# A change to a kernel

A Trainium2 kernel in raw Bass. Each change is traced through the code before it is run; then its result is given, and at the end why.

## The inputs

From the reference program:

~~~python
D_MODEL = 1024
BATCH = 1
SEQ = 1024
DEPTH = 2
DEC_BATCH = 8
DEC_SEQ = 8
PAST_LEN = 1024
PAGE_SIZE = 128
RWKV_HEADS = 12
RWKV_HS = 64
W_RWKV = RWKV_HEADS * RWKV_HS
LORA_W = 64
LORA_A = 64
LORA_V = 32
LNX_EPS = 64e-5
SHIFT_FIRST = 3 * W_RWKV + LORA_W + LORA_A
SHIFT_REST = SHIFT_FIRST + LORA_V
DIFF_HEADS = 6
DIFF_HD = 64
W_DIFF = DIFF_HEADS * 2 * DIFF_HD
MEM_TOKENS = 256
MEM_HEADS = 4
MEM_HD = 64
W_MEM = MEM_HEADS * MEM_HD
MIX = W_RWKV + W_MEM
ROPE_THETA = 10000.0
Q_BLOCK = 128
NORM_EPS = 1e-6
NEG_INF = -1e30
kernel_name = "yoco_rwkv7_diffattn_mem_decoder_step"
~~~

The reference program's inputs, by name, type and shape:

~~~text
x_prompt: float32 [1, 1024, 1024]
x_sample: float32 [8, 8, 1024]
mem_prompt: float32 [1, 256, 1024]
state_wkv: float32 [1, 8, 12, 64, 64]
state_shift: float32 [1, 8, 1024]
cache_k: float32 [80, 128, 6, 2, 64]
cache_v: float32 [80, 128, 6, 128]
cache_mem_k: float32 [2, 8, 256, 4, 64]
cache_mem_v: float32 [2, 8, 256, 4, 64]
page_table: int32 [8, 8]
norm_g: float32 [2, 1024]
a_w_in_first: float32 [1024, 3712]
a_mu_first: float32 [2432]
a_w_in_rest: float32 [0, 1024, 3744]
a_mu_rest: float32 [0, 2464]
a_w0: float32 [1, 768]
a_w_up: float32 [1, 64, 768]
a_a0: float32 [1, 768]
a_a_up: float32 [1, 64, 768]
a_v0: float32 [0, 768]
a_v_up: float32 [0, 32, 768]
a_k_k: float32 [1, 768]
a_k_a: float32 [1, 768]
a_r_k: float32 [1, 768]
a_lnx_g: float32 [1, 768]
a_lnx_b: float32 [1, 768]
kv_norm_g: float32 [1024]
kv_w: float32 [1024, 1536]
kv_k_g: float32 [64]
b_w_in: float32 [1, 1024, 2048]
b_q_g: float32 [1, 64]
b_lam: float32 [1, 4, 64]
b_subln_g: float32 [1, 128]
mem_norm_g: float32 [2, 1024]
mem_w_kv: float32 [2, 1024, 512]
mem_k_g: float32 [2, 64]
mem_q_g: float32 [2, 64]
w_out: float32 [2, 1024, 1024]
~~~

## The kernel

This version passes the check below. Parts that the changes do not touch are left out, as marked.

~~~python
import math
from contextlib import ExitStack
import numpy as np
import concourse.bass as bass
from concourse import mybir
F32 = mybir.dt.float32
I32 = mybir.dt.int32
ALU = mybir.AluOpType
ACT = mybir.ActivationFunctionType
X = mybir.AxisListType.X
P = 128
D = 1024
KC = D // P
SEQ = 1024
NT = SEQ // P
B = 8
TS = 8
NS = B * TS
TT = SEQ + NS
TX = TT + B
NTILE = NT + 1
# ... lines 22 to 25 left out
DH = 6
PAGES = 8
MEMT = 256
# ... lines 29 to 35 left out
def rows_of(n):
    return P if n < NT else NS
def make_constants():
    t = np.arange(P)
    parts, at = {}, 0
# ... lines 41 to 46 left out
        parts[name] = (at, a.shape[1])
# ... lines 48 to 52 left out
    early = at
# ... lines 54 to 77 left out
    half = 32
# ... lines 79 to 86 left out
    cuts = [0, early, late, at]
# ... lines 88 to 102 left out
for _name, _w in (("lnx_g", 768), ("lnx_b", 768), ("k_g", 64), ("q_g", 64), ("subln", 128), ("lam", 256),
# ... lines 104 to 108 left out
class Chain:
    def __init__(self, eng, sem):
        self.eng, self.sem, self.n = eng, sem, 0
    def __call__(self, ins):
        self.n += 1
        ins.then_inc(self.sem, 1)
# ... lines 115 to 121 stand in the diff
    def __enter__(self):
        self.ctx = ExitStack()
        self.signals = []
        return self
    def __exit__(self, *a):
        self.ctx.__exit__(*a)
        if a[0] is None:
            self.nc.clear_and_free_semaphores(self.signals)
            self.nc.all_engine_barrier()
    def sb(self, name, shape, dt=F32):
        return self.ctx.enter_context(self.nc.sbuf_tensor(f"{self.name}_{name}", shape, dt))
    def sem(self, name):
        if "stored" in name:
            return STORE_SIGNALS[f"{self.name}_{name}"]
        self.signals.append(self.nc.alloc_semaphore(f"{self.name}_{name}"))
        return self.signals[-1]
    def sems(self, names):
        return [self.sem(x) for x in names.split()]
    def block(self):
        return self.ctx.enter_context(self.nc.Block())
def bcast(ap, shape):
    return ap.broadcast_to(shape)
def load_tensors(nc, name, pairs, fills=()):
    with Stage(nc, name) as st:
        loaded, filled = st.sems("loaded filled")
        block = st.block()
        @block.sync
        def _(sp):
            for dst, src in pairs:
                sp.dma_start(dst, src).then_inc(loaded, 16)
            sp.wait_ge(loaded, 16 * len(pairs))
        if fills:
            @block.vector
            def _(dve):
                for dst, value in fills:
                    nc.vector.memset(dst, value).then_inc(filled, 1)
# ... lines 158 to 169 left out
def project(pe, wide, base, w, xT, width=TX, k_outer=False):
# ... lines 171 to 175 left out
def front(nc, i, mem, base, vecs, eps, masks, rows, x_sb, xT, wide, bank, omu, lora, up, rw_w, mkT, mv, spare, spare2, out_k, out_v, shifts):
    FIRST = 5
    GROUPED = [range(0, FIRST), range(FIRST, NTILE)]
    with Stage(nc, "front") as st:
# ... lines 180 to 197 left out
        x_loaded = [st.sem(f"x_loaded{n}") for n in range(NTILE)]
        w_loaded = [st.sem(f"w_loaded{layer}") for layer in range(2)]
# ... lines 200 to 207 left out
        block = st.block()
        last = NS + B
        ident = const_view([base], "ident")
# ... lines 211 to 302 left out
        def _(act):
# ... lines 304 to 314 left out
            def out(n):
                act.wait_ge(turned, 2 * n + 1)
                c = last if n == NT else P
                nc.scalar.copy(xT[:, 0:4, n * P:n * P + c],
                               ring(2 * n).rearrange("p (k t) -> p k t", k=4)[:, :, 0:c]).then_inc(act_out, 1)
# ... lines 320 to 355 left out
            for j, (a, b) in enumerate(COLS):
                ps, mu = wide[:, LEAD + a:LEAD + b], vec(vecs, "mu", 18)
                act.wait_ge(lora_mm, j + 1)
                if j < 2:
                    ins = nc.scalar.activation(prev[:, 1 + a:1 + b], ps, ACT.Copy, scale=mu)
                else:
                    nc.scalar.activation(prev[:, 1 + a:1 + SEQ], ps[:, 0:SEQ - a], ACT.Copy, scale=mu)
                    nc.scalar.activation(prev_s[:, :, 1:TS + 1], ps[:, SEQ - a:TT - a].rearrange("p (b t) -> p b t", b=B), ACT.Copy, scale=mu)
                    ins = nc.scalar.activation(prev_s[:, :, 0], ps[:, TT - a:TX - a], ACT.Copy, scale=mu)
# ... lines 365 to 374 left out
        def _(pool):
            pool.wait_ge(mxg0_ready, 1)
            nc.gpsimd.tensor_tensor(mxT[:, :, :], mxT[:, :, :], bcast(vec(vecs, "memg1").unsqueeze(2), [P, KC, MEMT]),
                                    ALU.mult).then_inc(mxg1_ready, 1)
        @block.vector
        def _(dve):
# ... lines 381 to 385 left out
            def out(n):
                dve.wait_ge(turned, 2 * n + 2)
                c = last if n == NT else P
                nc.vector.tensor_copy(xT[:, 4:8, n * P:n * P + c],
                                      ring(2 * n + 1).rearrange("p (k t) -> p k t", k=4)[:, :, 0:c]).then_inc(dve_out, 1)
            def sums(layer):
# ... lines 392 to 436 left out
            for j, (a, b) in enumerate(COLS):
# ... lines 438 to 440 left out
                ins = nc.vector.scalar_tensor_tensor(out=lora[:, a:e], in0=ps[:, 0:e - a], scalar=omu_, in1=prev[:, a:e], op0=ALU.mult,
                                                     op1=ALU.add)
                if j == 2:
                    ins = nc.vector.scalar_tensor_tensor(out=lora[:, SEQ:TT].rearrange("p (b t) -> p b t", b=B),
# ... lines 445 to 447 left out
CH = 64
NCHUNK = TT // CH
NPC = NCHUNK - 1
# ... lines 451 to 475 left out
def rwkv_pairs(nc, w_in, state_d, new_state_p, new_state_s, const, vecs, rows, omu, xT, wide, bank, lora, up, w, mq, y_m, y_last, y_d):
    ident = const_view(const, "ident")
# ... lines 478 to 480 left out
    half = [slice(0, HS), slice(HS, P)]
    with Stage(nc, "rwkv") as st:
# ... lines 483 to 494 left out
        mm_ = st.sb("mm", [P, NCHUNK, CH])
# ... lines 496 to 514 left out
        w_loaded = [st.sem(f"w_loaded{i}") for i in range(2)]
# ... lines 516 to 527 left out
        block = st.block()
# ... lines 529 to 533 left out
        JOBS = "KRVG"
# ... lines 535 to 605 left out
        def _(pe):
            def turned(out, src, d):
# ... lines 608 to 618 left out
            def projection_part(q, x):
# ... lines 620 to 624 left out
                if kind in JOBS:
                    load = JOBS.index(kind)
# ... lines 627 to 981 left out
        def _(dve):
# ... lines 983 to 1090 left out
            for p in range(PAIRS):
# ... lines 1092 to 1128 left out
                for n in range(NPC):
# ... lines 1130 to 1147 left out
                    if n == 6:
                        dve.wait_ge(sas_mm, p + 1)
                        link(nc.vector.tensor_copy(sas_sb[:, :], bank[:, 2, HS:2 * HS]))
                        for c, t in ((0, sas_sb[:, :]), (1, v_tok[:, NPC, :])):
                            ins = nc.vector.tensor_tensor(expd[:, c, :, :], bcast(own_seq.unsqueeze(2), [P, B, HS]),
# ... lines 1153 to 1169 left out
def gates_and_queries(nc, name, w_d, chunks, xT, gain, vecs, mq_g, const, wide, mqT, gates):
    JOBS = [("q", 0), ("q", 1), ("g", 0), ("s", 0), ("s", 1), ("g", 1)]
    with Stage(nc, name) as st:
        w = st.sb("w", [P, 4, KC, P])
        sq = st.sb("sq", [P, 2, TT])
        w_loaded = [st.sem(f"w_loaded{i}") for i in range(4)]
        gained, ready, q_read, s_read, g_read, tanh_ready, sq_ready, rn_ready, done = st.sems(
            "gained ready q_read s_read g_read tanh_ready sq_ready rn_ready done")
        block = st.block()
# ... lines 1179 to 1181 left out
        def _(sp):
            for j, c in enumerate(chunks):
                sp.dma_start(w[:, j, :, :].rearrange("p k c -> p (k c)"), w_d[c]).then_inc(w_loaded[j], 16)
        @block.gpsimd
        def _(pool):
            for j in range(len(chunks)):
                pool.wait_ge(w_loaded[j], 16)
                nc.gpsimd.tensor_tensor(w[:, j], w[:, j], bcast(gain.unsqueeze(2), [P, KC, P]), ALU.mult).then_inc(gained, 1)
# ... lines 1190 to 1240 left out
class FirstSums:
    def __init__(self, nc, w_d, w, ys, y_d, y_r, h, h_load, bank):
        self.nc, self.w_d, self.w, self.ys, self.y_d, self.y_r, self.h, self.h_load, self.bank = nc, w_d, w, ys, y_d, y_r, h, h_load, bank
        self.units = [(half, n) for half in range(2) for n in range(NTILE)]
        self.parts = [(u, k) for u in range(len(self.units)) for k in range(len(ys))]
        blocks = 84
        cuts = [p * blocks // (3 * NT) for p in range(3 * NT + 1)] + [88, 93, 102, len(self.parts)]
        self.share = [range(cuts[p], cuts[p + 1]) for p in range(POINTS)]
    def begin(self, st):
        self.w_loaded = [st.sem(f"w_loaded{half}") for half in range(2)]
        self.y_loaded = [st.sem(f"y_loaded{part}") for part in range(2)]
        self.h_loaded = [st.sem(f"h_loaded{n}") for n in range(NTILE)]
        self.unit_mm, self.added = st.sems("unit_mm added")
    def loads(self, sp):
        nk = len(self.ys)
        w_src = self.w_d.rearrange("p (k c) -> p k c", k=KC)
        def rows_in(n):
            r = rows_of(n)
            src = self.h_load[1] if n == NT else self.h_load[0][n * P:(n + 1) * P, :]
# ... lines 1260 to 1274 left out
    def pe(self, pe, point):
        for x in self.share[point]:
            u, k = self.parts[x]
            half, n = self.units[u]
            r = rows_of(n)
            if k == 0:
                pe.wait_ge(self.w_loaded[half], 16)
                pe.wait_ge(self.y_loaded[n >= 4], 16)
                if u >= 2:
                    pe.wait_ge(self.added, u - 1)
            mm = pe.matmul(self.bank[0:r, 5 + 2 * (u % 2), :], self.ys[k][:, n * P:n * P + r],
                           self.w[:, k, half * 512:(half + 1) * 512], start=(k == 0), stop=(k == len(self.ys) - 1))
            if k == len(self.ys) - 1:
                mm.then_inc(self.unit_mm, 1)
    def act(self, act, point):
        pass
    def dve(self, dve, point):
        for x in self.share[point]:
            u, k = self.parts[x]
            if k < len(self.ys) - 1:
                continue
            half, n = self.units[u]
            r = rows_of(n)
            dve.wait_ge(self.unit_mm, u + 1)
            dve.wait_ge(self.h_loaded[n], 16)
            hh = self.h[0:r, n, half * 512:(half + 1) * 512]
            self.nc.vector.tensor_tensor(hh, hh, self.bank[0:r, 5 + 2 * (u % 2), :], ALU.add).then_inc(self.added, 1)
class PromptGates:
    def __init__(self, nc, w_d, chunks, w, gain, xT, gates, bank):
        self.nc, self.w_d, self.chunks, self.w, self.gain, self.xT, self.gates, self.bank = nc, w_d, chunks, w, gain, xT, gates, bank
        last = len(chunks) - 2
        self.units = [(c, j) for c in range(last) for j in range(3)] + [(c, j) for j in range(3) for c in (last, last + 1)]
        self.parts = [(u, k) for u in range(len(self.units)) for k in range(KC)]
        cuts = [p * len(self.parts) // (3 * NT) for p in range(3 * NT + 1)] + [len(self.parts)] * 4
        self.share = [range(cuts[p], cuts[p + 1]) for p in range(POINTS)]
# ... lines 1310 to 1314 left out
    def begin(self, st):
        self.w_loaded = [st.sem(f"w_loaded{n}") for n in range(2)]
        self.gained, self.unit_mm, self.tanh_ready, self.read = st.sems("gained unit_mm tanh_ready read")
# ... lines 1318 to 1331 left out
    def pe(self, pe, point):
        for x in self.share[point]:
            u, k = self.parts[x]
            c, a, b, out = self.piece(u)
            if k == 0:
                pe.wait_ge(self.gained, c + 1)
                if u >= 2:
                    pe.wait_ge(self.read, u - 1)
            mm = pe.matmul(out, self.w[:, c % 2, k, :], self.xT[:, k, a:b], start=(k == 0), stop=(k == KC - 1))
            if k == KC - 1:
                mm.then_inc(self.unit_mm, 1)
# ... lines 1343 to 1349 left out
    def dve(self, dve, point):
        for x in self.share[point]:
            u, k = self.parts[x]
            if k == KC - 1:
                c, a, b, ps = self.piece(u)
                g = self.gates[c][:, a:b]
                dve.wait_ge(self.tanh_ready, u + 1)
                self.nc.vector.scalar_tensor_tensor(out=g, in0=g, scalar=1.0, in1=ps, op0=ALU.add, op1=ALU.mult).then_inc(self.read, 1)
def memory_attention(nc, name, layer, mqT, mkT, mv, cmk, cmv, gates, const, ones, bank, between, scratch=None, ahead=()):
    ident = const_view(const, "ident")
    SC = HS ** -0.5
    with Stage(nc, name) as st:
# ... lines 1362 to 1385 left out
        block = st.block()
        @block.sync
        def _(sp):
            between.loads(sp)
            between.before_keys(sp)
            for c in range(2):
                sp.dma_start(kn[:, :, c, :], cmk[layer][:, c * P:(c + 1) * P, :].rearrange("b p d -> p b d")).then_inc(k_loaded, 16)
            between.before_values(sp)
            for c in range(2):
                sp.dma_start(vn[:, :, c, :], cmv[layer][:, c * P:(c + 1) * P, :].rearrange("b p d -> p b d")).then_inc(v_loaded, 16)
            for dst, src in ahead:
                sp.dma_start(dst, src).then_inc(ahead_loaded, 16)
            if ahead:
                sp.wait_ge(ahead_loaded, 16 * len(ahead))
        @block.gpsimd
        def _(pool):
            between.pool(pool)
        @block.tensor
        def _(pe):
# ... lines 1405 to 1425 left out
            for n in range(NT):
# ... lines 1427 to 1430 left out
                for part in range(2):
                    if 2 * n + part >= 1:
                        pe.wait_ge(pT_ready, 2 * n + part)
                    for i in range(4):
                        hh = 2 * part + i // 2
# ... lines 1436 to 1488 left out
        def _(act):
# ... lines 1490 to 1492 left out
            def exps(n):
# ... lines 1494 to 1496 left out
                for i in range(4):
                    ins = nc.scalar.activation(pr[:, n % 2, i, :], bank[:, 2 * (n % 2) + i // 2, (i % 2) * MEMT:(i % 2 + 1) * MEMT],
# ... lines 1499 to 1521 left out
        def _(dve):
# ... lines 1523 to 1561 left out
            for i in range(2):
                ins = nc.vector.tensor_scalar(dg[:, i * P:(i + 1) * P], ident[:, :], mxT[:, i:i + 1], None, ALU.mult)
# ... lines 1564 to 1581 left out
def weights_in(scratch):
    return scratch[:, :, :].rearrange("p k t -> p (k t)")[:, 0:KC * D].rearrange("p (k c) -> p k c", k=KC)
def last_sums_and_norm(nc, name, w, ys, h, xT, bank, ident, h_store):
# ... lines 1585 to 1587 left out
    with Stage(nc, name) as st:
# ... lines 1589 to 1592 left out
        cleared, unit_mm, added, rstd_ready, xn_ready, turned, act_out, dve_out, act_chain, stored = st.sems(
            "cleared unit_mm added rstd_ready xn_ready turned act_out dve_out act_chain stored")
        block = st.block()
# ... lines 1596 to 1598 left out
        def _(pool):
            for m, n in enumerate(ORDER):
                r = rows_of(n)
                pool.wait_ge(added, 2 * m + 2)
                pool.dma_start(h_store[1] if n == NT else h_store[0][n * P:(n + 1) * P, :], h[0:r, n, :]).then_inc(stored, 16)
            pool.wait_ge(stored, 16 * NTILE)
        @block.tensor
        def _(pe):
            def products(tiles):
                for n in tiles:
                    r = rows_of(n)
                    for half in range(2):
                        j = 2 * AT[n] + half
                        if j >= 4:
                            pe.wait_ge(added, j - 3)
# ... lines 1614 to 1616 left out
                        mm.then_inc(unit_mm, 1)
            def turns(tiles):
                for n in tiles:
                    m, r = AT[n], rows_of(n)
                    pe.wait_ge(xn_ready, m + 1)
                    for half in range(2):
# ... lines 1623 to 1627 left out
                        mm.then_inc(turned, 1)
# ... lines 1629 to 1634 left out
        def _(act):
            link = Chain(act, act_chain)
            def roots(tiles):
                for n in tiles:
                    m, r = AT[n], rows_of(n)
                    act.wait_ge(added, 2 * m + 2)
# ... lines 1641 to 1644 left out
            def out(tiles):
                for n in tiles:
                    m, r = AT[n], rows_of(n)
                    act.wait_ge(turned, 2 * m + 1)
                    nc.scalar.copy(xT[:, 0:4, n * P:n * P + r], ring(2 * m).rearrange("p (k t) -> p k t", k=4)[:, :, 0:r]).then_inc(act_out, 1)
# ... lines 1650 to 1656 left out
        def _(dve):
            def adds(tiles):
                for n in tiles:
                    r = rows_of(n)
                    for half in range(2):
                        j = 2 * AT[n] + half
                        dve.wait_ge(unit_mm, j + 1)
                        hh = h[0:r, n, half * 512:(half + 1) * 512]
                        nc.vector.tensor_tensor(hh, hh, bank[0:r, j % 4, :], ALU.add).then_inc(added, 1)
            def scales(g):
                dve.wait_ge(rstd_ready, g + 1)
                for n in GROUPED[g]:
                    m, r = AT[n], rows_of(n)
                    if m >= 3:
                        dve.wait_ge(turned, 2 * m - 4)
                    nc.vector.tensor_scalar(scaled[0:r, m % 3, :], h[0:r, n, :], rstd[0:r, m:m + 1], None, ALU.mult).then_inc(xn_ready, 1)
            def out(tiles):
                for n in tiles:
                    m, r = AT[n], rows_of(n)
                    dve.wait_ge(turned, 2 * m + 2)
                    nc.vector.tensor_copy(xT[:, 4:8, n * P:n * P + r],
                                          ring(2 * m + 1).rearrange("p (k t) -> p k t", k=4)[:, :, 0:r]).then_inc(dve_out, 1)
            nc.vector.memset(ss[:, :], 1.0).then_inc(cleared, 1)
            adds(GROUPED[0])
            for g in range(1, len(GROUPED)):
                adds(GROUPED[g])
                scales(g - 1)
# ... lines 1684 to 1731 stand in the diff
        w = st.sb("w", [P, 2, KC, W])
        raw = st.sb("raw", [P, NTILE, W])
        rot = st.sb("rot", [P, NTILE, W])
        sq = st.sb("sq", [P, 2, W])
        ss = st.sb("ss", [P, NTILE * 6])
        w_loaded = [st.sem(f"w_loaded{i}") for i in range(2)]
        (gained, mm_done, raw_ready, sq_ready, ss_ready, rs_ready, rot_ready, turned, turned_out, v_ready, k_stored,
         v_stored, zeroed, dve_chain, act_chain) = st.sems(
            "gained mm_done raw_ready sq_ready ss_ready rs_ready rot_ready turned turned_out v_ready k_stored "
            "v_stored zeroed dve_chain act_chain")
        block = st.block()
# ... lines 1743 to 1745 left out
        def _(sp):
            for i, (kind, half) in enumerate(GRP):
                src = q_w[half] if kind == "q" else kv_w[half + 2 * (kind == "v")]
                if i >= 2:
                    sp.wait_ge(mm_done, NTILE * (i - 1))
                sp.dma_start(w[:, i % 2, :, :].rearrange("p k c -> p (k c)"), src).then_inc(w_loaded[i % 2], 16)
        @block.gpsimd
        def _(pool):
            def gained_weights(i):
                kind = GRP[i][0]
                g = vec(vecs, "bg" if kind == "q" else "kvg")
                pool.wait_ge(w_loaded[i % 2], 16 * (i // 2 + 1))
# ... lines 1758 to 1760 left out
            for i, (kind, half) in enumerate(GRP):
                if i + 1 < len(GRP):
                    gained_weights(i + 1)
                for n in range(NTILE):
                    r = rows_of(n)
                    if kind == "v":
                        dst = v_out[1] if n == NT else v_out[0][n * P:(n + 1) * P, :]
                        pool.wait_ge(v_ready, NTILE * nv + n + 1)
                        pool.dma_start(dst[:, half * W:(half + 1) * W], V[0:r, n, half * W:(half + 1) * W]).then_inc(v_stored, 16)
                    elif kind == "k":
                        dst = k_out[1] if n == NT else k_out[0][n * P:(n + 1) * P, :]
                        if n == 0:
                            pool.wait_ge(rot_ready, nk + 1)
                        pool.dma_start(dst[:, half * W:(half + 1) * W], rot[0:r, n, :]).then_inc(k_stored, 16)
# ... lines 1775 to 1779 left out
        def _(pe):
            nn = 0
            def turn(g):
                pe.wait_ge(rot_ready, g + 1)
                for n in range(NTILE):
# ... lines 1785 to 1790 left out
                    mm.then_inc(turned, 1)
            for i in range(len(GRP)):
                pe.wait_ge(gained, i + 1)
                for n in range(NTILE):
# ... lines 1795 to 1801 left out
                    mm.then_inc(mm_done, 1)
# ... lines 1803 to 1807 left out
        def _(act):
            link = Chain(act, act_chain)
            nn = nv = 0
            def turn_out(g):
                dst, half = ((KT, 0), (KT, 1), (QT, 0), (QT, 1))[g]
# ... lines 1813 to 1882 left out
        block = st.block()
        lv = row(rows2, "lam").rearrange("p (a b d) -> p a b d", a=2, b=2)
        @block.vector
        def _(dve):
            link = Chain(dve, chain)
            link(nc.vector.tensor_tensor(prod[:, :, :], lv[:, :, 0, :], lv[:, :, 1, :], ALU.mult))
            nc.vector.tensor_reduce(two[:, :], prod[:, :, :], X, ALU.add).then_inc(summed, 1)
            dve.wait_ge(exp_ready, 1)
            link(nc.vector.tensor_tensor(lam[:, :], two[:, 1:2], two[:, 0:1], ALU.subtract))
            link(nc.vector.tensor_scalar(lam[:, :], lam[:, :], -LAM_INIT, None, ALU.add))
            link(nc.vector.tensor_scalar(subs[:, :], row(rows2, "subln"), 1.0 - LAM_INIT, None, ALU.mult))
        @block.scalar
        def _(act):
            act.wait_ge(summed, 1)
            nc.scalar.activation(two[:, :], two[:, :], ACT.Exp).then_inc(exp_ready, 1)
def prompt_attention(nc, KT, QT, V, lam, causal, ident, wide, bank, scratch):
# ... lines 1899 to 1902 left out
    with Stage(nc, "attn") as st:
# ... lines 1904 to 1913 left out
        block = st.block()
# ... lines 1915 to 1980 left out
        def _(act):
# ... lines 1982 to 1988 left out
            def out_small(m):
                h, i = small(m)
                act.wait_ge(os_mm, m + 1)
                nc.scalar.activation(QT[:, h, i * P:(i + 1) * P], bank[:, 7, 0:P], ACT.Copy, scale=invs[:, m % 2, 0:1]).then_inc(os_out, 1)
            exps(0, True)
            for m in range(M):
# ... lines 1995 to 2003 left out
                nc.scalar.activation(QT[:, h, i * P:(i + 1) * P], bank[:, 7, 0:P], ACT.Copy, scale=invb[:, m % 2, 0:1]).then_inc(ob_out, 1)
# ... lines 2005 to 2009 left out
        def _(pool):
            link = Chain(pool, pool_chain)
            def combine(p, ratio):
                link(nc.gpsimd.tensor_scalar(p[:, 1, :], p[:, 1, :], ratio[:, 0:1], None, ALU.mult))
                return nc.gpsimd.tensor_tensor(p[:, 0, :], p[:, 0, :], p[:, 1, :], ALU.add)
            for m in range(M):
                pool.wait_ge(ratiob_ready, m + 1)
                combine(prob_big(m)[:, :, 512:width(big(m))], ratiob).then_inc(rest_ready, 1)
                pool.wait_ge(ratios_ready, m + 1)
                combine(prob_small(m)[:, :, 0:width(small(m))], ratios).then_inc(small_ready, 1)
        @block.vector
        def _(dve):
# ... lines 2022 to 2035 left out
            for m in range(M):
# ... lines 2037 to 2040 left out
                nc.vector.scalar_tensor_tensor(out=p[:, 0, :], in0=p[:, 1, :], scalar=ratiob[:, 0:1], in1=p[:, 0, :], op0=ALU.mult,
                                               op1=ALU.add).then_inc(first_ready, 1)
                dve.wait_ge(exps_ready, 2 * m + 2)
                ratio_of(lss[:, m % 2, :], invs[:, m % 2, :], ratios).then_inc(ratios_ready, 1)
                if m + 1 < M:
                    maxima(m + 1, True)
                L = width(big(m))
                dve.wait_ge(rest_turned, m + 1)
# ... lines 2049 to 2061 stand in the diff
        def _(act):
            link = Chain(act, act_chain)
            for h in range(DH):
                if h >= 2:
                    act.wait_ge(ss_ready, h - 1)
                nc.scalar.activation(sq[:, h % 2, :, :], o(h), ACT.Square).then_inc(sq_ready, 1)
            act.wait_ge(ss_ready, DH)
            link(nc.scalar.activation(ss[:, :], ss[:, :], ACT.Ln, scale=1.0 / P, bias=eps_tile(nc)[:, 0:1]))
            nc.scalar.activation(ss[:, :], ss[:, :], ACT.Exp, scale=-0.5).then_inc(rs_ready, 1)
        @block.vector
        def _(dve):
            link = Chain(dve, dve_chain)
            def gated(j):
                h, half = divmod(j, 2)
                dve.wait_ge(turned, j + 1)
                y = gates[:, h, half * 512:(half + 1) * 512]
                nc.vector.scalar_tensor_tensor(out=y, in0=bank[:, j % 8, :], scalar=0.5, in1=y, op0=ALU.mult,
                                               op1=ALU.mult).then_inc(y_ready, 1)
            for h in range(DH):
                dve.wait_ge(sq_ready, h + 1)
                nc.vector.tensor_reduce(ss[:, h * NT:(h + 1) * NT], sq[:, h % 2, :, :], X, ALU.add).then_inc(ss_ready, 1)
            dve.wait_ge(rs_ready, 1)
            for h in range(DH):
                link(nc.vector.tensor_tensor(o(h), o(h), bcast(ss[:, h * NT:(h + 1) * NT].unsqueeze(2), [P, NT, P]), ALU.mult))
                nc.vector.tensor_tensor(o(h), o(h), bcast(subs[:, :].unsqueeze(1), [P, NT, P]), ALU.mult).then_inc(on_ready, 1)
# ... lines 2087 to 2089 left out
            gated(2 * DH - 2)
            gated(2 * DH - 1)
        @block.tensor
        def _(pe):
            for j in range(2 * DH):
                h, half = divmod(j, 2)
                pe.wait_ge(on_ready, h + 1)
                if j >= 8:
                    pe.wait_ge(y_ready, j - 7)
                for i in range(4):
# ... lines 2100 to 2106 stand in the diff
    QG = 32
    WC = 4 * TS
    flat = scratch[:, :, :].rearrange("p k t -> p (k t)")
    KR, VR = 6, 10
    NPG = B * PAGES
    isc, join, own8 = (const_view(const, x) for x in ("isc", "join", "own8"))
    with Stage(nc, "samp") as st:
# ... lines 2114 to 2116 left out
        probs = flat[0:R, at + 1536:at + 1536 + PAGES * P]
# ... lines 2118 to 2120 left out
        weights = spare[:, :, :].rearrange("p k t -> p (k t)")[:, 0:(PAGES + 1) * DH * WC].rearrange("p (g h x) -> p g h x", g=PAGES + 1, h=DH)
        queries = flat[:, at + 2560:at + 2560 + 2 * DH * QG].rearrange("p (r g j z x) -> p r g j z x", r=2, g=2, j=H3, z=2)
        new_probs = st.sb("new_probs", [R, NS])
        joined = st.sb("joined", [R, W])
        mx = st.sb("mx", [R, 2])
        ls = st.sb("ls", [R, 2])
        coef = st.sb("coef", [R, 1])
        ss = st.sb("ss", [P, 4])
        pages = st.sb("pages", [1, NPG], I32)
# ... lines 2130 to 2138 stand in the diff
        w_of = bank[:, 6, 0:(PAGES + 1) * W].rearrange("p (g h t) -> p g h t", g=PAGES + 1, h=DH)
        out_of = bank[:, 2, :]
        @block.sync
        def _(sp):
            sp.dma_start(pages[:, :], pages_d).then_inc(pages_loaded, 16)
            sp.wait_ge(pages_loaded, 16)
            for g in range(NPG):
                page = sp.value_load(pages[0:1, g:g + 1], min_val=0, max_val=cache_k.shape[0] - 1)
# ... lines 2147 to 2152 stand in the diff
            for g in range(NPG):
                page = pool.value_load(pages[0:1, g:g + 1], min_val=0, max_val=cache_k.shape[0] - 1)
                if g >= VR:
                    pool.wait_ge(v_used, g - VR + 1)
                pool.dma_start(vp[:, g % VR, :], cache_v[bass.ds(page, 1), :, :].rearrange("a p c -> p (a c)")).then_inc(v_loaded[g % VR], 16)
        @block.tensor
        def _(pe):
            def turn(j):
# ... lines 2161 to 2165 left out
                for i in range(H3):
                    mm = pe.transpose(bank[:, 4 + half, i * P:(i + 1) * P], kp[:, g % KR, (H3 * half + i) * P:(H3 * half + i + 1) * P],
                                      ident[:, :])
                mm.then_inc(turned, 1)
# ... lines 2170 to 2190 left out
            def turn_weights(b):
                pe.wait_ge(join_ready, b + 1)
                for pg in range(PAGES):
                    pe.matmul(bank[:, 6, pg * W:(pg + 1) * W], probs[:, pg * P:(pg + 1) * P], joined[:, :], start=True, stop=True)
                pe.matmul(bank[0:NS, 6, PAGES * W:(PAGES + 1) * W], new_probs[:, :], joined[:, :], start=True, stop=True).then_inc(w_mm, 1)
            def values(b):
                def out(h):
                    at = (h // 4 * 2 + b // 4) * P
                    return out_of[h % 4 * WC:(h % 4 + 1) * WC, at:at + P]
                pe.wait_ge(w_ready, b + 1)
                for pg in range(PAGES):
                    g = b * PAGES + pg
                    pe.wait_ge(v_loaded[g % VR], 16 * (g // VR + 1))
                    for h in range(DH):
                        mm = pe.matmul(out(h), weights[:, pg, h, :], vp[:, g % VR, h * P:(h + 1) * P], start=False, stop=False)
                    mm.then_inc(v_used, 1)
                for h in range(DH):
# ... lines 2208 to 2214 stand in the diff
                    turn(2 * g)
# ... lines 2216 to 2221 stand in the diff
                    values(b - 1)
                turn_weights(b)
            values(B - 1)
            pe.wait_ge(o_ready, 1)
# ... lines 2226 to 2231 stand in the diff
            for b in range(B):
                for pg in range(PAGES):
                    g = b * PAGES + pg
                    act.wait_ge(turned, 2 * g + 1)
                    if g >= 2:
# ... lines 2237 to 2243 left out
            nc.scalar.activation(squares, out_of, ACT.Square).then_inc(sq_ready, 1)
            act.wait_ge(ss_ready, 1)
            link(nc.scalar.activation(ss[:, :], ss[:, :], ACT.Ln, scale=1.0 / P, bias=eps_tile(nc)[:, 0:1]))
            nc.scalar.activation(ss[:, :], ss[:, :], ACT.Exp, scale=-0.5).then_inc(rs_ready, 1)
        @block.vector
        def _(dve):
# ... lines 2250 to 2253 left out
            link(nc.vector.scalar_tensor_tensor(out=coef[:, :], in0=isc[0:R, 1:2], scalar=lam[0:R, 0:1], in1=isc[0:R, 0:1],
                                                op0=ALU.mult, op1=ALU.add))
            def fill_queries(b):
                for c in range(2):
                    d = slice(c * HS, (c + 1) * HS)
                    for g in range(2):
                        link(nc.vector.tensor_copy(queries[d, b % 2, g, :, g, c * TS:(c + 1) * TS],
                                                   QT[d, H3 * g:H3 * (g + 1), SEQ + b * TS:SEQ + (b + 1) * TS]))
                dve.sem_inc(q_ready, 1)
            fill_queries(0)
            for b in range(B):
                before = slice((b - 1) * TS, b * TS)
                for pg in range(PAGES):
                    g = b * PAGES + pg
                    dve.wait_ge(turned, 2 * g + 2)
# ... lines 2269 to 2274 stand in the diff
                link(nc.vector.tensor_tensor(new_of, new_of, own8[0:R, :], ALU.add))
                nc.vector.tensor_reduce(mx[:, 0:1], scores_of, X, ALU.max)
                link(nc.vector.tensor_reduce(mx[:, 1:2], new_of, X, ALU.max))
                if b >= 1:
                    link(nc.vector.memset(new_probs[:, before], 0.0))
                link(nc.vector.tensor_tensor(mx[:, 0:1], mx[:, 0:1], mx[:, 1:2], ALU.max))
                nc.vector.tensor_scalar(mx[:, 0:1], mx[:, 0:1], -1.0, None, ALU.mult).then_inc(mx_ready, 1)
                dve.wait_ge(exp_ready, b + 1)
                link(nc.vector.tensor_tensor(ls[:, 0:1], ls[:, 0:1], ls[:, 1:2], ALU.add))
# ... lines 2284 to 2286 left out
                if b >= 1:
                    dve.wait_ge(o_mm, b)
                    nc.vector.memset(weights[:, :, :, (b - 1) % 4 * TS:((b - 1) % 4 + 1) * TS], 0.0)
                dve.wait_ge(w_mm, b + 1)
                mine = slice(b % 4 * TS, (b % 4 + 1) * TS)
                link(nc.vector.tensor_copy(weights[:, 0:PAGES, :, mine], w_of[:, 0:PAGES]))
                nc.vector.tensor_copy(weights[0:NS, PAGES, :, mine], w_of[0:NS, PAGES]).then_inc(w_ready, 1)
            dve.wait_ge(sq_ready, 1)
            nc.vector.tensor_reduce(ss[:, :], squares.rearrange("p (s e) -> p s e", s=4), X, ALU.add).then_inc(ss_ready, 1)
            dve.wait_ge(rs_ready, 1)
            o = normed.rearrange("p (s e) -> p s e", s=4)
            link(nc.vector.tensor_tensor(o, out_of.rearrange("p (s e) -> p s e", s=4), bcast(ss[:, :].unsqueeze(2), [P, 4, P]), ALU.mult))
            nc.vector.tensor_tensor(o, o, bcast(subs[:, :].unsqueeze(1), [P, 4, P]), ALU.mult).then_inc(o_ready, 1)
            dve.wait_ge(o_turned, 1)
            for s, heads in ((0, 4), (1, 2)):
                for part in range(2):
                    y = gates[:, 4 * s:4 * s + heads, SEQ + part * WC:SEQ + (part + 1) * WC]
# ... lines 2304 to 2309 stand in the diff
            return ctx.enter_context(nc.sbuf_tensor(name, shape, dt))
        psum = ctx.enter_context(nc.psum_tensor("psum", [P, 4096], F32))
        wide = psum[:, :]
        bank = psum[:, :].rearrange("p (b c) -> p b c", b=8)
        for name in STORES:
            STORE_SIGNALS[name] = nc.alloc_semaphore(name)
# ... lines 2316 to 2319 left out
        ident = const_view([base], "ident")
        (y_p, y_s, st_p, sh_p, k_p, v_p, mk_p, mv_p, st_s, sh_s, k_s, v_s) = outs
        i = ins
        y_d = nc.dram_tensor("gated", (P, KC, TT), F32).ap()
        xT = sb("xT", [P, KC, TX])
        mkT = sb("mkT", [P, 2, 2, MEMT])
        mv = sb("mv", [P, 2, 2, MEMT])
        mq = sb("mq", [P, 2, TT])
        y_m = sb("y_m", [P, 2, TT])
        y_last = sb("y_last", [P, TT])
        with ExitStack() as c2:
            lora = c2.enter_context(nc.sbuf_tensor("lora", [P, TT], F32))
            up = c2.enter_context(nc.sbuf_tensor("up", [P, 6 * P], F32))
            omu = c2.enter_context(nc.sbuf_tensor("omu", [P, 19], F32))
            masks = c2.enter_context(nc.sbuf_tensor("masks", [P, _CONST[1].shape[1]], F32))
            rows = c2.enter_context(nc.sbuf_tensor("rows", [P, NROW // 2], F32))
            const = [base, masks]
# ... lines 2337 to 2342 left out
        const = [base, None, late]
        rows2 = sb("rows2", [P, NROW2])
        ones = sb("ones", [P, P])
        h_d = nc.dram_tensor("residual", (TT, D), F32).ap()
        h_tiles = (h_d[0:SEQ, :], h_d[SEQ:TT, :])
        with ExitStack() as c1:
            y_r = c1.enter_context(nc.sbuf_tensor("y_r", [P, 5, TT], F32))
            h = c1.enter_context(nc.sbuf_tensor("h0", [P, NTILE, D], F32))
            w2 = c1.enter_context(nc.sbuf_tensor("w2", [P, 2, D], F32))
            first = FirstSums(nc, i["w_out"][0], weights_in(xT), [y_r[:, k, :] for k in range(5)] + [y_last[:, :]], y_d, y_r, h,
                              (i["x_p"], i["x_s"]), bank)
            memory_attention(nc, "mem0", 0, mq, mkT, mv, i["cmk"], i["cmv"], y_m, const, ones, bank, first,
                             ahead=[(w2[:, :, :].rearrange("p k c -> p (k c)"), i["w_out"][0][:, 6 * D:8 * D]),
                                    (late[:, :], i["const2"]), (rows2[:, :], i["rows2"].partition_broadcast(P))])
            last_sums_and_norm(nc, "out0", w2, [y_m[:, k, :] for k in range(2)], h, xT, bank, ident, h_tiles)
        KT = sb("KT", [P, DH, TT])
        QT = sb("QT", [P, DH, TT])
        V = sb("V", [P, NTILE, 768])
        keys_values_queries(nc, i["kv_w"], i["b_q"], vecs, rows2, const, ident, xT, bank, KT, QT, V, (k_p, k_s), (v_p, v_s))
        yT = sb("yT1", [P, 6, TT])
        y = [yT[:, k, :] for k in range(6)] + [y_m[:, k, :] for k in range(2)]
        lam = sb("lam", [P, 1])
        subs = sb("subs", [P, P])
        lambda_row(nc, rows2, lam, subs)
        gates_and_queries(nc, "gq1", i["b_in"], [0, 1, 8, 9], xT, vec(vecs, "bg"), vecs, vec(vecs, "mq1"), const, wide, mq, y[6:8])
        with nc.sbuf_tensor("gate_w", [P, 2, KC, P], F32) as gate_w:
# ... lines 2369 to 2378 stand in the diff
           (2, 1, MEMT, 4, 64), (2, 1, MEMT, 4, 64), (1, B, HEADS, HS, HS), (1, B, D), (B, TS, 6, 2, 64), (B, TS, 6, 128)]
def _chunks(w, width):
    k, c = w.shape
    return np.ascontiguousarray(w.reshape(KC, P, c // width, width).transpose(2, 1, 0, 3)).reshape(c // width, P, KC * width)
def _layout(a):
# ... lines 2384 to 2406 left out
def kernel(**inputs):
# ... lines 2408 to 2410 left out
    arrays, ins = {}, {}
    for name, a in _layout(inputs).items():
        a = np.ascontiguousarray(a)
        arrays[f"in_{name}"] = a
        ins[name] = nc.dram_tensor(f"in_{name}", a.shape, mybir.dt.from_np(a.dtype), kind="ExternalInput").ap()
# ... lines 2416 to 2419 left out
~~~

## The check

Each version is built for the chip and then run in the instruction-level simulator with its race detector on. The run must end, and the outputs must be finite and agree with the reference within bounds. A version can fail by a data race, a semaphore race, a deadlock, NaN or inf, wrong values, a read of memory that it has not written, or a refusal by the build. The simulator fills memory that was never written with NaN and refuses most reads of bytes that still belong to an earlier tile.

## Change 1, to the kernel above

~~~diff
--- before.py
+++ after.py
@@ -115,7 +115,7 @@
         self.eng.wait_ge(self.sem, self.n)
 STORE_SIGNALS = {}
 STORES = ("front_shift_stored front_kv_stored rwkv_stored rwkv_y_stored out0_stored kvq_k_stored kvq_v_stored "
-          "out1_stored").split()
+          "samp_stored").split()
 class Stage:
     def __init__(self, nc, name):
         self.nc, self.name = nc, name
@@ -1684,48 +1684,6 @@
                 out(GROUPED[g - 1])
             scales(len(GROUPED) - 1)
             out(GROUPED[-1])
-def out_project(nc, name, w_d, yT, h, bank, scratch, h_load, h_store):
-    with Stage(nc, name) as st:
-        w = weights_in(scratch)
-        w_loaded, mm_done, added, stored = st.sems("w_loaded mm_done added stored")
-        h_loaded = [st.sem(f"h_loaded{n}") for n in range(NTILE)]
-        block = st.block()
-        @block.sync
-        def _(sp):
-            for half in range(2):
-                sp.dma_start(w[:, 4 * half:4 * half + 4, :].rearrange("p k c -> p (k c)"),
-                             w_d[:, 4 * half * D:4 * (half + 1) * D]).then_inc(w_loaded, 16)
-            for n in range(NTILE):
-                r = rows_of(n)
-                sp.dma_start(h[n][0:r, :], h_load[1] if n == NT else h_load[0][n * P:(n + 1) * P, :]).then_inc(h_loaded[n], 16)
-        @block.gpsimd
-        def _(pool):
-            for n in range(NTILE):
-                r = rows_of(n)
-                pool.wait_ge(added, 2 * n + 2)
-                pool.dma_start(h_store[1] if n == NT else h_store[0][n * P:(n + 1) * P, :], h[n][0:r, :]).then_inc(stored, 16)
-            pool.wait_ge(stored, 16 * NTILE)
-        @block.tensor
-        def _(pe):
-            pe.wait_ge(w_loaded, 32)
-            for j in range(2 * NTILE):
-                n, half = j // 2, j % 2
-                if j >= 8:
-                    pe.wait_ge(added, j - 7)
-                r = rows_of(n)
-                for k in range(KC):
-                    mm = pe.matmul(bank[0:r, j % 8, :], yT[k][:, n * P:n * P + r], w[:, k, half * 512:(half + 1) * 512],
-                                   start=(k == 0), stop=(k == KC - 1))
-                mm.then_inc(mm_done, 1)
-        @block.vector
-        def _(dve):
-            for j in range(2 * NTILE):
-                n, half = j // 2, j % 2
-                r = rows_of(n)
-                dve.wait_ge(mm_done, j + 1)
-                dve.wait_ge(h_loaded[n], 16)
-                hh = h[n][0:r, half * 512:(half + 1) * 512]
-                nc.vector.tensor_tensor(hh, hh, bank[0:r, j % 8, :], ALU.add).then_inc(added, 1)
 def keys_values_queries(nc, kv_w, q_w, vecs, rows2, const, ident, xT, bank, KT, QT, V, k_out, v_out):
     W = 384
     with Stage(nc, "kvq") as st:
@@ -2049,13 +2007,18 @@
                 nc.vector.tensor_copy(wT_big[:, 512:L], bank[:, 6, 0:L - 512]).then_inc(rest_out, 1)
                 if m + 1 < M:
                     maxima(m + 1, False)
-def prompt_outputs(nc, QT, subs, gates, ident, bank):
+def prompt_outputs(nc, QT, subs, gates, ident, bank, ahead):
     with Stage(nc, "attno") as st:
         sq = st.sb("sq", [P, 2, NT, P])
         ss = st.sb("ss", [P, DH * NT])
-        sq_ready, ss_ready, rs_ready, on_ready, turned, y_ready, dve_chain, act_chain = st.sems(
-            "sq_ready ss_ready rs_ready on_ready turned y_ready dve_chain act_chain")
+        sq_ready, ss_ready, rs_ready, on_ready, turned, y_ready, ahead_loaded, dve_chain, act_chain = st.sems(
+            "sq_ready ss_ready rs_ready on_ready turned y_ready ahead_loaded dve_chain act_chain")
         block = st.block()
+        @block.sync
+        def _(sp):
+            for dst, src in ahead:
+                sp.dma_start(dst, src).then_inc(ahead_loaded, 16)
+            sp.wait_ge(ahead_loaded, 16 * len(ahead))
         def o(h):
             return QT[:, h, 0:SEQ].rearrange("p (n e) -> p n e", n=NT)
         @block.scalar
@@ -2100,7 +2063,80 @@
                     n = 4 * half + i
                     mm = pe.transpose(bank[:, j % 8, i * P:(i + 1) * P], QT[:, h, n * P:(n + 1) * P], ident[:, :])
                 mm.then_inc(turned, 1)
-def sample_attention(nc, pages_d, cache_k, cache_v, KT, QT, V, lam, subs, gates, const, ident, bank, wide, scratch, spare):
+class PromptSums:
+    def __init__(self, nc, w, ys, h, h_last, h_load, h_store, early, bank):
+        self.nc, self.w, self.ys, self.h, self.h_last, self.h_load, self.h_store, self.early, self.bank = (
+            nc, w, ys, h, h_last, h_load, h_store, early, bank)
+        self.units = [(n, half) for n in range(NT) for half in range(2)]
+        self.parts = [(u, k) for u in range(len(self.units)) for k in range(KC)]
+        count = B * PAGES
+        cuts = [g * len(self.parts) // count for g in range(count + 1)]
+        self.share = [range(cuts[g], cuts[g + 1]) for g in range(count)]
+    def begin(self, st):
+        self.h_loaded = {n: st.sem(f"h_loaded{n}") for n in range(self.early, NTILE)}
+        self.unit_mm, self.added, self.last_mm, self.last_added, self.stored = st.sems("unit_mm added last_mm last_added stored")
+    def out(self, u):
+        return self.bank[:, 3 + 4 * (u % 2), :]
+    def load(self, sp, n):
+        sp.dma_start(self.h[n], self.h_load[0][n * P:(n + 1) * P, :]).then_inc(self.h_loaded[n], 16)
+    def load_last(self, sp):
+        for half in range(2):
+            sp.dma_start(self.h_last[half * NS:(half + 1) * NS, :], self.h_load[1][:, half * 512:(half + 1) * 512]).then_inc(
+                self.h_loaded[NT], 16)
+    def store(self, sp, n):
+        sp.wait_ge(self.added, 2 * n + 2)
+        sp.dma_start(self.h_store[0][n * P:(n + 1) * P, :], self.h[n]).then_inc(self.stored, 16)
+    def page(self, sp, g):
+        if g % 8 == 2 and self.early + g // 8 < NT:
+            self.load(sp, self.early + g // 8)
+        if g == 60:
+            self.load_last(sp)
+        if g % 8 == 7 and g >= 16:
+            self.store(sp, (g - 15) // 8)
+    def finish(self, sp):
+        for n in range((B * PAGES - 1 - 15) // 8 + 1, NT):
+            self.store(sp, n)
+        sp.wait_ge(self.last_added, 1)
+        for half in range(2):
+            sp.dma_start(self.h_store[1][:, half * 512:(half + 1) * 512], self.h_last[half * NS:(half + 1) * NS, :]).then_inc(self.stored, 16)
+        sp.wait_ge(self.stored, 16 * (NT + 2))
+    def pe(self, pe, g):
+        for x in self.share[g]:
+            u, k = self.parts[x]
+            n, half = self.units[u]
+            if k == 0 and u >= 2:
+                pe.wait_ge(self.added, u - 1)
+            mm = pe.matmul(self.out(u), self.ys[k][:, n * P:(n + 1) * P], self.w[k][:, half * 512:(half + 1) * 512],
+                           start=(k == 0), stop=(k == KC - 1))
+            if k == KC - 1:
+                mm.then_inc(self.unit_mm, 1)
+    def dve(self, dve, g):
+        for x in self.share[g]:
+            u, k = self.parts[x]
+            if k == KC - 1:
+                n, half = self.units[u]
+                dve.wait_ge(self.unit_mm, u + 1)
+                if n >= self.early:
+                    dve.wait_ge(self.h_loaded[n], 16)
+                hh = self.h[n][:, half * 512:(half + 1) * 512]
+                self.nc.vector.tensor_tensor(hh, hh, self.out(u), ALU.add).then_inc(self.added, 1)
+    def pe_last(self, pe, y_ready):
+        pe.wait_ge(self.added, len(self.units))
+        for k in list(range(DH, KC)) + list(range(DH)):
+            if k == 0:
+                pe.wait_ge(y_ready, 1)
+            for half in range(2):
+                mm = pe.matmul(self.bank[half * NS:(half + 1) * NS, 3 + 4 * half, :], self.ys[k][:, SEQ:TT],
+                               self.w[k][:, half * 512:(half + 1) * 512], start=(k == DH), stop=(k == DH - 1))
+        mm.then_inc(self.last_mm, 1)
+    def dve_last(self, dve):
+        dve.wait_ge(self.last_mm, 1)
+        dve.wait_ge(self.h_loaded[NT], 32)
+        for half in range(2):
+            hh = self.h_last[half * NS:(half + 1) * NS, :]
+            ins = self.nc.vector.tensor_tensor(hh, hh, self.bank[half * NS:(half + 1) * NS, 3 + 4 * half, :], ALU.add)
+        ins.then_inc(self.last_added, 1)
+def sample_attention(nc, pages_d, cache_k, cache_v, KT, QT, V, lam, subs, gates, const, ident, bank, wide, scratch, spare, between):
     R = DH * 2 * TS
     W = DH * TS
     H3 = 3
@@ -2130,9 +2166,10 @@
         k_loaded = [st.sem(f"k_loaded{i}") for i in range(KR)]
         v_loaded = [st.sem(f"v_loaded{i}") for i in range(VR)]
         (pages_loaded, q_ready, turned, act_out, dve_out, k_used, s_mm, mx_ready, exp_ready, join_ready, w_mm, w_ready, o_mm,
-         sq_ready, ss_ready, rs_ready, o_ready, o_turned, v_used, dve_chain, act_chain) = st.sems(
+         sq_ready, ss_ready, rs_ready, o_ready, o_turned, y_ready, v_used, dve_chain, act_chain) = st.sems(
             "pages_loaded q_ready turned act_out dve_out k_used s_mm mx_ready exp_ready join_ready w_mm w_ready o_mm "
-            "sq_ready ss_ready rs_ready o_ready o_turned v_used dve_chain act_chain")
+            "sq_ready ss_ready rs_ready o_ready o_turned y_ready v_used dve_chain act_chain")
+        between.begin(st)
         block = st.block()
         scores_of = wide[0:R, 0:PAGES * P]
         new_of = bank[0:R, 6, PAGES * W + W:PAGES * W + W + TS]
@@ -2147,6 +2184,8 @@
                 if g >= KR:
                     sp.wait_ge(turned, 2 * (g - KR + 1))
                 sp.dma_start(kp[:, g % KR, :], cache_k[bass.ds(page, 1), :, :].rearrange("a p c -> p (a c)")).then_inc(k_loaded[g % KR], 16)
+                between.page(sp, g)
+            between.finish(sp)
         @block.gpsimd
         def _(pool):
             pool.wait_ge(pages_loaded, 16)
@@ -2208,7 +2247,7 @@
                     mm = pe.matmul(out(h), weights[0:NS, PAGES, h, :], V[0:NS, NT, h * P:(h + 1) * P], start=False, stop=(b == B - 1 and h >= 2))
                 mm.then_inc(o_mm, 1)
             pe.wait_ge(q_ready, 1)
-            pe.matmul(out_of, weights[:, 0, 0:4, :].rearrange("p h x -> p (h x)"), KT[:, 0, 0:512], start=True, stop=False)
+            pe.matmul(out_of, weights[:, 0, 0:4, :].rearrange("p h x -> p (h x)"), KT[:, DH - 1, 0:512], start=True, stop=False)
             for b in range(B):
                 for pg in range(PAGES):
                     g = b * PAGES + pg
@@ -2216,6 +2255,7 @@
                     turn(2 * g + 1)
                     if pg:
                         scores(g - 1)
+                    between.pe(pe, g)
                 scores(b * PAGES + PAGES - 1)
                 new_scores(b)
                 if b >= 1:
@@ -2226,6 +2266,7 @@
             for i in range(4):
                 mm = pe.transpose(bank[:, 4, i * P:(i + 1) * P], normed[:, i * P:(i + 1) * P], ident[:, :])
             mm.then_inc(o_turned, 1)
+            between.pe_last(pe, y_ready)
         @block.scalar
         def _(act):
             link = Chain(act, act_chain)
@@ -2269,6 +2310,7 @@
                     if g >= 2:
                         dve.wait_ge(k_used, g - 1)
                     nc.vector.tensor_copy(kT[:, g % 2, 1, :], bank[:, 5, 0:H3 * P]).then_inc(dve_out, 1)
+                    between.dve(dve, g)
                 if b + 1 < B:
                     fill_queries(b + 1)
                 dve.wait_ge(s_mm, b + 1)
@@ -2304,6 +2346,8 @@
                     i = 2 * s + part
                     link(nc.vector.scalar_tensor_tensor(out=y, in0=bank[:, 4, i * P:i * P + heads * WC].rearrange("p (h t) -> p h t", h=heads),
                                                         scalar=0.5, in1=y, op0=ALU.mult, op1=ALU.mult))
+            dve.sem_inc(y_ready, 1)
+            between.dve_last(dve)
 def build(nc, ins, outs):
     with ExitStack() as ctx:
         def sb(name, shape, dt=F32):
@@ -2369,10 +2413,14 @@
             prompt = PromptGates(nc, i["b_in"], list(range(2, 8)), gate_w, vec(vecs, "bg"), xT, y, bank)
             memory_attention(nc, "mem1", 1, mq, mkT, mv, i["cmk"], i["cmv"], y_m, const, ones, bank, prompt, xT)
         prompt_attention(nc, KT, QT, V, lam, const_view(const, "causal"), ident, wide, bank, xT)
-        sample_attention(nc, i["pages"], i["cache_k"], i["cache_v"], KT, QT, V, lam, subs, yT, const, ident, bank, wide, xT, mq)
-        prompt_outputs(nc, QT, subs, yT, ident, bank)
-        h_rows = [t[:, :, :].rearrange("p k t -> p (k t)")[:, n * D:(n + 1) * D] for t, count in ((KT, 6), (QT, 3)) for n in range(count)]
-        out_project(nc, "out1", i["w_out"][1], y, h_rows, bank, xT, h_tiles, (y_p, y_s))
+        dead_v = V[:, 0:NT, :].rearrange("p n c -> p (n c)")
+        w_rows = [dead_v[:, k * D:(k + 1) * D] for k in range(6)] + [KT[:, k, 0:D] for k in (3, 4)]
+        h_rows = [KT[:, n, 0:D] for n in range(3)] + [QT[:, n, 0:D] for n in range(5)]
+        prompt_outputs(nc, QT, subs, yT, ident, bank,
+                       ahead=[(w_rows[k], i["w_out"][1][:, k * D:(k + 1) * D]) for k in range(KC)] +
+                       [(h_rows[n], h_tiles[0][n * P:(n + 1) * P, :]) for n in range(3)])
+        sums = PromptSums(nc, w_rows, y, h_rows, QT[:, DH - 1, 0:512], h_tiles, (y_p, y_s), 3, bank)
+        sample_attention(nc, i["pages"], i["cache_k"], i["cache_v"], KT, QT, V, lam, subs, yT, const, ident, bank, wide, xT, mq, sums)
 _OUTS = [(SEQ, D), (NS, D), (HEADS, HS, HS), (1, D), (SEQ, 768), (SEQ, 768), (2, MEMT, 256), (2, MEMT, 256),
          (B, HEADS, HS, HS), (B, D), (NS, 768), (NS, 768)]
 _SHAPES = [(1, SEQ, D), (B, TS, D), (1, 1, HEADS, HS, HS), (1, 1, D), (1, SEQ, 6, 2, 64), (1, SEQ, 6, 128),
~~~

### Trace

1. The hunks in order.
 - `STORES`: `out1_stored` becomes `samp_stored`.
 - `out_project` is deleted, with its weights in `xT`, its eight-bank rotation and its waits.
 - `prompt_outputs` gains a sync block that loads `ahead` on the new semaphore `ahead_loaded`.
 - The new class `PromptSums` touches banks 3 and 7, rows `h`, `h_last`, and the semaphores `h_loaded3..8`, `unit_mm`, `added`, `last_mm`, `last_added`, `stored`.
 - `sample_attention` gets `between`, a semaphore `y_ready`, `between.begin(st)`, hooks on SP, PE and DVE, and a dummy matmul that reads `KT[:, DH - 1, 0:512]`.
 - `build` runs `prompt_outputs` before `sample_attention`, and puts weights in dead `V` and `KT`, and residual rows in `KT` and `QT`.

2. Names and semaphores. `between.begin(st)` runs in `Stage(nc, "samp")`. `st.sem("stored")` has "stored" in its name, so it returns `STORE_SIGNALS["samp_stored"]`, which the new `STORES` list creates. The others are allocated: six `h_loaded` plus `unit_mm added last_mm last_added`. No printed name in samp collides: `turned`, `v_used` and `y_ready` differ from these. This closes.

3. Shapes of the new operands. `dead_v` flattens V's 8 rows of 768 into 6144 columns, which is 6 × 1024, so k = 0..5 fit exactly. `KT[:, 3]` and `KT[:, 4]` give k = 6, 7. `h_rows` are KT rows 0..2 and QT rows 0..4, each 1024 of 1088 columns. `h_last` is `QT[:, 5, 0:512]`. All regions are disjoint, and sample columns SEQ:TT and V's tile NT are untouched. Eight weight blocks and three row tiles make 11 DMAs, and SP waits for 176, the full count. This closes.

4. Does a load overwrite something still needed? In attno, V and KT rows 0..4 are filled; prompt attention, which used them, has left its stage through `all_engine_barrier`. The attno code works on QT, `sq`, `ss` and `gates` only. In samp, the printed reads are `QT[d, ..., SEQ + b * TS:...]`, `V[0:NS, NT, ...]` and `KT[:, DH - 1, 0:512]`, row 5, which no load touches and which holds finite keys. QT rows 0..5 were transposed in attno, and `gated` waits for every `turned` before that stage ends. The store of V in kvq, `pool.dma_start(... V[0:r, n, ...]).then_inc(v_stored, 16)`, reads V by DMA; the lines that might wait for it are left out, so no finding can rest there.

5. PSUM. Samp uses `wide[0:R, 0:1024]`, banks 0 and 1; `out_of`, bank 2; turns in 4 and 5; `w_of` and `new_of` in 6, up to column 488. `out(u)` is bank 3 for even u and 7 for odd u. The printed lines place nothing else there. On reuse, unit u waits `added >= u - 1`, which means unit u - 2 has been added. The DVE add waits `unit_mm >= u + 1`. This orders both sides of each bank.

6. The last tile. `pe_last` waits `added >= 16`, then runs k = 6, 7, 0..5 with `start=(k == DH)` (k = 6, first) and `stop=(k == DH - 1)` (k = 5, last). Half 0 goes to partitions 0:64 of bank 3, half 1 to 64:128 of bank 7: different banks. The Trainium skill's PSUM page says that the first matmul of a group clears the written bits of its bank × quadrants; the two groups share neither. `y_ready` is raised by `dve.sem_inc` after a `link`, and `Chain` waits for the linked instruction, so yT's sample columns are written. The DVE add takes SBUF and PSUM operands both starting at partition 64. Both halves of `h_last` arrive by two DMAs, and the wait is for 32. This closes.

7. Can PE, DVE and SP block each other mid-loop? There are 16 units × 8 = 128 parts over 64 points, two per g. Unit u starts at g = 4u and ends at g = 4u + 3. At g = 8, u = 2, PE waits `added >= 1`: unit 0 ended at g = 3, and DVE adds it at its own point 3, whose waits (`turned` 8, `k_used` 2) PE has already met. At g = 60, u = 15 waits `added >= 14`, unit 13, ended at g = 55. The same shape holds, with no cycle.

8. Row loads. `if g % 8 == 2 and self.early + g // 8 < NT` fires at g = 2, 10, 18, 26, 34 for n = 3, 4, 5, 6, 7; g = 42 gives 8, refused. Unit 6 (n = 3) is added at g = 27 and unit 14 (n = 7) at g = 59, each after its load is issued. SP reaches those points since `turned, 2 * (g - KR + 1)` concerns earlier pages. `load_last` is issued at g = 60. All rows are loaded.

9. Row stores: is every n of 0..7 stored once? `if g % 8 == 7 and g >= 16: self.store(sp, (g - 15) // 8)`.
 - g = 7 and g = 15 are excluded by `g >= 16`.
 - g = 23: (23 - 15) // 8 = 1, with wait `added >= 4`, met when unit 3 (ended at g = 15) is added.
 - g = 31: 2; 39: 3; 47: 4; 55: 5.
 - g = 63: 48 // 8 = 6, wait `added >= 14`, met after g = 55.
 - `finish`: `range((64 - 1 - 15) // 8 + 1, NT)` is range(7, 8), so n = 7.
 The stored set is n = 1..7. Tile 0 would need g = 15, and 15 is less than 16. No other line calls `store`.

10. The final count. Seven tile stores raise `stored` by 7 × 16 = 112. The two `h_last` stores add 32, making 144. Then `sp.wait_ge(self.stored, 16 * (NT + 2))` asks for 160. Could another instruction supply 16? `samp_stored` is a fresh signal in `STORES`, obtained by `st.sem("stored")` in this stage; the printed samp code increments it only in `store` and `finish`. The former users of "stored" raise their own names, such as `out0_stored`. The Trainium skill's DMA page says that each DMA brings its semaphore by the full 16 when its data has landed, so no DMA gives more here. SP therefore stops at 144 for ever, and the stage's closing barrier is never reached.

11. Could something fail before that wait? `last_added` is reached: `dve_last` needs `last_mm`, which needs `added` 16 and `y_ready`, both shown met. The y_p rows of tile 0 would also stay unwritten, but the comparison of outputs comes only if the run ends, which it does not.

12. Weighing. The hang of step 10 is certain on every schedule: 9 stores against a wait for 10. The missing rows of y_p are the same omission seen later. The V store in kvq is the one earlier possibility, and its lines are left out. The forecast is a hang, with SP waiting on `samp_stored` at 144 of 160.

Verdict before the run: it deadlocks (chance of passing: 3 in 100).

### Result

The version deadlocked.

~~~text
DeadlockException: Deadlock detected!
simulate(): machine quiescent with 5 timeline(s) still parked — deadlock:
  Core 0: SP is stuck at I-22221 (UnconditionalBranch, just after kernel.py:2101): samp_stored (Sem107) is 144 and must be >= 160. Everything found on this core that adds to it has run; SP I-18612 (DMACopy, kernel.py:2101) is the last in program order.
  Core 0: PL is stuck at I-22235 (EventSemaphore, just before kernel.py:129): barrier_Pool_Activation_PE_DVE_SP_gather (Sem96) is 3 and must be >= 4. SP I-22232 (Drain, just after kernel.py:2101) would add 1, but comes 1 instruction after I-22221, where SP is stuck; 4 more instructions would add to it.
  Core 0: ACT is stuck at I-22227 (EventSemaphore, just after kernel.py:2288): barrier_Pool_Activation_PE_DVE_SP_release (Sem97) is 0 and must be >= 1. PL I-22236 (EventSemaphore, just before kernel.py:129) would add 4, but comes 1 instruction after I-22235, where PL is stuck; 1 more instruction would add to it.
  Core 0: DVE is stuck at I-22231 (EventSemaphore, just after kernel.py:2137): barrier_Pool_Activation_PE_DVE_SP_release (Sem97) is 0 and must be >= 1. PL I-22236 (EventSemaphore, just before kernel.py:129) would add 4, but comes 1 instruction after I-22235, where PL is stuck; 1 more instruction would add to it.
  Core 0: PE is stuck at I-22229 (EventSemaphore, just after kernel.py:2129): barrier_Pool_Activation_PE_DVE_SP_release (Sem97) is 0 and must be >= 1. PL I-22236 (EventSemaphore, just before kernel.py:129) would add 4, but comes 1 instruction after I-22235, where PL is stuck; 1 more instruction would add to it.
~~~

## Trying a fix

Steps 9 and 10 of the trace found this fault. SP is stuck with `samp_stored` at 144 of 160: nine stores of 16 against `16 * (NT + 2)`. The missing store is tile 0's, refused at g = 15 by `g >= 16` in `page`. The other four parked engines wait only at the closing barrier.

~~~diff
--- before.py
+++ after.py
@@ -2092,5 +2092,5 @@
         if g == 60:
             self.load_last(sp)
-        if g % 8 == 7 and g >= 16:
+        if g % 8 == 7 and g >= 15:
             self.store(sp, (g - 15) // 8)
     def finish(self, sp):
~~~

Tile 0 is now stored at g = 15, after `added >= 2`. Unit 1 ends at g = 7, and its add needs no page beyond those already issued, so the new wait closes no cycle. Ten stores give 160, and `finish` still starts at tile 7. The deadlock hid the comparison of outputs, so wrong values could still show; the operand regions, row loads and sums recount correctly, which keeps that risk small. Chance of passing: 92 in 100.

The patched version passed the check.

The patched version passed; it was not run on a chip. The run confirms that the ten stores reach the final count and that the output comparison, which the deadlock had hidden, succeeds. The patch cures the fault: tile 0 is really written, and the final wait is unchanged. It gives up nothing of the change, and the bound in `finish` needs no matching edit, since its tail still starts at tile 7.

## Why change 1 failed

The rule is the code's own arithmetic, together with the Trainium skill's DMA page: a completed DMA brings its semaphore its 16 and no more, so a wait for `16 * (NT + 2)` needs ten stores: one for each of the eight prompt tiles and two for the halves of the last tile. Before the change, `out_project` issued its stores in one `for n in range(NTILE)` loop and waited for `16 * NTILE`, so the loop and the count could not disagree.

A chip would hang too, since no other printed instruction raises this semaphore (not run on a chip).

The trace in hindsight. The forecast was right; steps 9 and 10 decided it, and they hold. One number in step 5 is false: `new_of` spans columns 432 to 440 of bank 6 (`PAGES * W + W` is 432 with `W` at 48, plus `TS`), so the printed uses of that bank end at column 440, not 488. They stay inside bank 6, and the finding about banks 3 and 7 stands. Step 4 says that attno works on QT, `sq`, `ss` and `gates` only, but it also uses `subs`, `ident` and `bank`; none of these is a target of the `ahead` loads.

Step 4 left open the V store in kvq, whose waiting lines are left out; the pass of the patched version shows no fault there in the simulator. It also covers, in the simulator, the checks of banks, row loads and the last tile in steps 3 and 5 to 8, which the one-line repair does not alter.

To carry over. When stores are spread over the trips of a loop and finished in a tail, list each tile the two parts issue, including the first, and compare the total of increments with the final wait.
